# Renumbering and rescheduling the shared PSUM-bank uses in the expert loop, and starting the first gather before the item list is built

A Trainium2 kernel in raw Bass, reviewed for correctness before it was run.

## The reference

~~~python
import math
import jax, jax.numpy as jnp
from jax import lax
import numpy as np
D_MODEL = 1024
BATCH = 1
SEQ = 256
DEPTH = 2
DEC_BATCH = 8
DEC_SEQ = 1
PAST_LEN = 2048
PAGE_SIZE = 128
SSD_EXPAND = 2
D_INNER = SSD_EXPAND * D_MODEL
SSD_HEADDIM = 64
SSD_HEADS = D_INNER // SSD_HEADDIM
SSD_GROUPS = 4
HEADS_PER_GROUP = SSD_HEADS // SSD_GROUPS
D_STATE = 128
CONV_W = 4
CONV_DIM = D_INNER + 2 * SSD_GROUPS * D_STATE
SSD_CHUNK = 128
D_SGU = 2 * D_MODEL
SGU_HEADS = 8
SGU_HEAD_DIM = D_SGU // SGU_HEADS
SGU_CHUNK = 128
D_FF_DENSE = 2816
N_EXPERTS = 8
TOP_K = 2
D_FF_EXPERT = 3584
N_SSD = (DEPTH + 1) // 2
N_SGU = DEPTH // 2
EPS = 1e-5
kernel_name = "hybrid_ssd_chunkmlp_moe_decode_step"
def rmsnorm(x, g):
    xf = x.astype(jnp.float32)
    y = xf * lax.rsqrt(jnp.mean(xf * xf, axis=-1, keepdims=True) + EPS)
    return (y * g.astype(jnp.float32)).astype(x.dtype)
def layernorm(x, g, b):
    xf = x.astype(jnp.float32)
    mu = jnp.mean(xf, axis=-1, keepdims=True)
    var = jnp.mean(jnp.square(xf - mu), axis=-1, keepdims=True)
    y = (xf - mu) * lax.rsqrt(var + EPS) * g.astype(jnp.float32) + b.astype(jnp.float32)
    return y.astype(x.dtype)
def causal_dwconv(xpad, w, b, length):
    out = b + sum(xpad[:, k:k + length] * w[k] for k in range(CONV_W))
    return out
def ssd_chunked(x, dt, a_neg, Bm, Cm):
    b, l = x.shape[:2]
    nc = l // SSD_CHUNK
    q = SSD_CHUNK
    xc = x.reshape(b, nc, q, SSD_GROUPS, HEADS_PER_GROUP, SSD_HEADDIM)
    dtc = dt.reshape(b, nc, q, SSD_GROUPS, HEADS_PER_GROUP)
    Bc = Bm.reshape(b, nc, q, SSD_GROUPS, D_STATE)
    Cc = Cm.reshape(b, nc, q, SSD_GROUPS, D_STATE)
    la_cs = jnp.cumsum(dtc * a_neg.reshape(SSD_GROUPS, HEADS_PER_GROUP), axis=2)
    xdt = xc * dtc[..., None]
    seg = la_cs[:, :, :, None] - la_cs[:, :, None, :]
    causal = jnp.tril(jnp.ones((q, q), dtype=bool))[:, :, None, None]
    decay = jnp.exp(jnp.where(causal, seg, -jnp.inf))
    cb = jnp.einsum('bcign,bcjgn->bcijg', Cc, Bc)
    y_diag = jnp.einsum('bcijgr,bcjgrp->bcigrp', cb[..., None] * decay, xdt)
    decay_to_end = jnp.exp(la_cs[:, :, -1:] - la_cs)
    chunk_states = jnp.einsum('bcjgn,bcjgrp->bcgrpn', Bc, xdt * decay_to_end[..., None])
    chunk_decay = jnp.exp(la_cs[:, :, -1])
    def step(hs, inp):
        st, dec = inp
        return dec[..., None, None] * hs + st, hs
    h0 = jnp.zeros((b, SSD_GROUPS, HEADS_PER_GROUP, SSD_HEADDIM, D_STATE), jnp.float32)
    h_final, h_prev = lax.scan(step, h0, (jnp.moveaxis(chunk_states, 1, 0).astype(jnp.float32),
                                          jnp.moveaxis(chunk_decay, 1, 0)))
    h_prev = jnp.moveaxis(h_prev, 0, 1)
    y_off = jnp.einsum('bcign,bcgrpn->bcigrp', Cc, h_prev) * jnp.exp(la_cs)[..., None]
    y = (y_diag + y_off).reshape(b, l, SSD_HEADS, SSD_HEADDIM)
    return y, h_final.reshape(b, SSD_HEADS, SSD_HEADDIM, D_STATE)
def ssd_recurrent(x, dt, a_neg, Bm, Cm, h0):
    b, l = x.shape[:2]
    xs = x.reshape(b, l, SSD_GROUPS, HEADS_PER_GROUP, SSD_HEADDIM)
    dts = dt.reshape(b, l, SSD_GROUPS, HEADS_PER_GROUP)
    a = a_neg.reshape(SSD_GROUPS, HEADS_PER_GROUP)
    hs0 = h0.reshape(b, SSD_GROUPS, HEADS_PER_GROUP, SSD_HEADDIM, D_STATE).astype(jnp.float32)
    def step(hs, inp):
        xt, dtt, bt, ct = inp
        upd = jnp.einsum('bgn,bgrp->bgrpn', bt, xt * dtt[..., None])
        hs = (jnp.exp(dtt * a)[..., None, None] * hs + upd).astype(jnp.float32)
        yt = jnp.einsum('bgn,bgrpn->bgrp', ct, hs)
        return hs, yt
    tmajor = lambda t: jnp.moveaxis(t, 1, 0)
    h_final, ys = lax.scan(step, hs0, (tmajor(xs), tmajor(dts), tmajor(Bm), tmajor(Cm)))
    y = jnp.moveaxis(ys, 0, 1).reshape(b, l, SSD_HEADS, SSD_HEADDIM)
    return y, h_final.reshape(b, SSD_HEADS, SSD_HEADDIM, D_STATE)
def ssd_mixer(h, conv_prev, ssm_prev, w_in, conv_w, conv_b, dt_bias, a_log, d_skip, gnorm_w, w_out):
    b, L, _ = h.shape
    proj = h @ w_in
    z = proj[..., :D_INNER]
    xbc = proj[..., D_INNER:D_INNER + CONV_DIM]
    dt_raw = proj[..., D_INNER + CONV_DIM:]
    if conv_prev is None:
        conv_prev = jnp.zeros((b, CONV_W - 1, CONV_DIM), xbc.dtype)
    xpad = jnp.concatenate([conv_prev.astype(xbc.dtype), xbc], axis=1)
    new_conv = xpad[:, -(CONV_W - 1):]
    xbc = jax.nn.silu(causal_dwconv(xpad, conv_w, conv_b, L))
    xs = xbc[..., :D_INNER].reshape(b, L, SSD_HEADS, SSD_HEADDIM)
    Bm = xbc[..., D_INNER:D_INNER + SSD_GROUPS * D_STATE].reshape(b, L, SSD_GROUPS, D_STATE)
    Cm = xbc[..., D_INNER + SSD_GROUPS * D_STATE:].reshape(b, L, SSD_GROUPS, D_STATE)
    dt = jax.nn.softplus(dt_raw.astype(jnp.float32) + dt_bias.astype(jnp.float32))
    a_neg = -jnp.exp(a_log.astype(jnp.float32))
    if ssm_prev is None:
        y, new_ssm = ssd_chunked(xs, dt, a_neg, Bm, Cm)
    else:
        y, new_ssm = ssd_recurrent(xs, dt, a_neg, Bm, Cm, ssm_prev)
    y = y + d_skip.astype(jnp.float32)[:, None] * xs.astype(jnp.float32)
    yg = y.reshape(b, L, D_INNER) * jax.nn.silu(z.astype(jnp.float32))
    yg = yg.reshape(b, L, SSD_GROUPS, D_INNER // SSD_GROUPS)
    yg = yg * lax.rsqrt(jnp.mean(yg * yg, axis=-1, keepdims=True) + EPS)
    yg = yg.reshape(b, L, D_INNER) * gnorm_w.astype(jnp.float32)
    return (yg.astype(h.dtype) @ w_out).astype(h.dtype), new_ssm, new_conv
def sgu_mixer(h, w_in, b_in, ln_g, ln_b, w_s, b_s, w_out):
    b, L, _ = h.shape
    uv = jax.nn.gelu(h @ w_in + b_in, approximate=False)
    u, v = uv[..., :D_SGU], uv[..., D_SGU:]
    v = layernorm(v, ln_g, ln_b)
    q = min(L, SGU_CHUNK)
    nc = L // q
    vc = v.reshape(b, nc, q, SGU_HEADS, SGU_HEAD_DIM)
    ws = jnp.tril(w_s[:, :q, :q])
    s = jnp.einsum('gij,bcjgd->bcigd', ws, vc) + jnp.transpose(b_s[:, :q])[None, None, :, :, None]
    y = u * s.reshape(b, L, D_SGU).astype(u.dtype)
    return (y @ w_out).astype(h.dtype), v
def swiglu(h, w_gu, w_down, d_ff):
    gu = h @ w_gu
    return (jax.nn.silu(gu[..., :d_ff]) * gu[..., d_ff:]) @ w_down
def moe_swiglu(h, w_router, w_gu, w_down):
    logits = (h @ w_router).astype(jnp.float32)
    top_v, top_i = lax.top_k(logits, TOP_K)
    gates = jax.nn.softmax(top_v, axis=-1)
    combine = jnp.sum(jax.nn.one_hot(top_i, N_EXPERTS, dtype=jnp.float32) * gates[..., None], axis=-2)
    out = jnp.zeros(h.shape, jnp.float32)
    for e in range(N_EXPERTS):
        out = out + combine[..., e:e + 1] * swiglu(h, w_gu[e], w_down[e], D_FF_EXPERT).astype(jnp.float32)
    return out.astype(h.dtype)
def setup_inputs(seed: int = 0) -> dict:
    key = jax.random.key(seed)
    ks = iter(jax.random.split(key, 40))
    nrm = lambda shape, scale: jax.random.normal(next(ks), shape, jnp.float32) * scale
    d_in_proj = 2 * D_INNER + 2 * SSD_GROUPS * D_STATE + SSD_HEADS
    dt0 = jnp.exp(jax.random.uniform(next(ks), (N_SSD, SSD_HEADS), jnp.float32,
                                     minval=math.log(1e-3), maxval=math.log(1e-1)))
    inp = {
        "x_prompt": nrm((BATCH, SEQ, D_MODEL), 1.0),
        "x_sample": nrm((DEC_BATCH, DEC_SEQ, D_MODEL), 1.0),
        "state_ssm": nrm((N_SSD, DEC_BATCH, SSD_HEADS, SSD_HEADDIM, D_STATE), 0.1),
        "state_conv": nrm((N_SSD, DEC_BATCH, CONV_W - 1, CONV_DIM), 1.0),
        "norm_mix": 1.0 + nrm((DEPTH, D_MODEL), 0.05),
        "norm_ffn": 1.0 + nrm((DEPTH, D_MODEL), 0.05),
        "norm_final": 1.0 + nrm((D_MODEL,), 0.05),
        "ssd_w_in": nrm((N_SSD, D_MODEL, d_in_proj), D_MODEL ** -0.5),
        "ssd_conv_w": nrm((N_SSD, CONV_W, CONV_DIM), CONV_W ** -0.5),
        "ssd_conv_b": nrm((N_SSD, CONV_DIM), 0.02),
        "ssd_dt_bias": dt0 + jnp.log(-jnp.expm1(-dt0)),
        "ssd_a_log": jnp.log(jax.random.uniform(next(ks), (N_SSD, SSD_HEADS), jnp.float32, minval=1.0, maxval=16.0)),
        "ssd_d": 1.0 + nrm((N_SSD, SSD_HEADS), 0.1),
        "ssd_gnorm": 1.0 + nrm((N_SSD, D_INNER), 0.05),
        "ssd_w_out": nrm((N_SSD, D_INNER, D_MODEL), D_INNER ** -0.5),
        "sgu_w_in": nrm((N_SGU, D_MODEL, 2 * D_SGU), D_MODEL ** -0.5),
        "sgu_b_in": nrm((N_SGU, 2 * D_SGU), 0.02),
        "sgu_ln_g": 1.0 + nrm((N_SGU, D_SGU), 0.05),
        "sgu_ln_b": nrm((N_SGU, D_SGU), 0.02),
        "sgu_w_s": nrm((N_SGU, SGU_HEADS, SGU_CHUNK, SGU_CHUNK), SGU_CHUNK ** -0.5),
        "sgu_b_s": 1.0 + nrm((N_SGU, SGU_HEADS, SGU_CHUNK), 0.1),
        "sgu_w_out": nrm((N_SGU, D_SGU, D_MODEL), D_SGU ** -0.5),
        "ffn_w_gu": nrm((N_SSD, D_MODEL, 2 * D_FF_DENSE), D_MODEL ** -0.5),
        "ffn_w_down": nrm((N_SSD, D_FF_DENSE, D_MODEL), D_FF_DENSE ** -0.5),
        "moe_w_router": nrm((N_SGU, D_MODEL, N_EXPERTS), D_MODEL ** -0.5),
        "moe_w_gu": nrm((N_SGU, N_EXPERTS, D_MODEL, 2 * D_FF_EXPERT), D_MODEL ** -0.5),
        "moe_w_down": nrm((N_SGU, N_EXPERTS, D_FF_EXPERT, D_MODEL), D_FF_EXPERT ** -0.5),
    }
    return inp
def reference(x_prompt, x_sample, state_ssm, state_conv, norm_mix, norm_ffn, norm_final,
              ssd_w_in, ssd_conv_w, ssd_conv_b, ssd_dt_bias, ssd_a_log, ssd_d, ssd_gnorm, ssd_w_out,
              sgu_w_in, sgu_b_in, sgu_ln_g, sgu_ln_b, sgu_w_s, sgu_b_s, sgu_w_out,
              ffn_w_gu, ffn_w_down, moe_w_router, moe_w_gu, moe_w_down):
    hp, hs = x_prompt, x_sample
    ssm_p, conv_p, ssm_s, conv_s, v_s = [], [], [], [], []
    for i in range(DEPTH):
        j = i // 2
        a_p, a_s = rmsnorm(hp, norm_mix[i]), rmsnorm(hs, norm_mix[i])
        if i % 2 == 0:
            prm = (ssd_w_in[j], ssd_conv_w[j], ssd_conv_b[j], ssd_dt_bias[j], ssd_a_log[j],
                   ssd_d[j], ssd_gnorm[j], ssd_w_out[j])
            yp, sp, cp = ssd_mixer(a_p, None, None, *prm)
            ys, ss, cs = ssd_mixer(a_s, state_conv[j], state_ssm[j], *prm)
            ssm_p.append(sp); conv_p.append(cp); ssm_s.append(ss); conv_s.append(cs)
        else:
            prm = (sgu_w_in[j], sgu_b_in[j], sgu_ln_g[j], sgu_ln_b[j], sgu_w_s[j], sgu_b_s[j], sgu_w_out[j])
            yp, _ = sgu_mixer(a_p, *prm)
            ys, vs = sgu_mixer(a_s, *prm)
            v_s.append(vs)
        hp = hp + yp
        hs = hs + ys
        a_p, a_s = rmsnorm(hp, norm_ffn[i]), rmsnorm(hs, norm_ffn[i])
        if i % 2 == 0:
            hp = hp + swiglu(a_p, ffn_w_gu[j], ffn_w_down[j], D_FF_DENSE)
            hs = hs + swiglu(a_s, ffn_w_gu[j], ffn_w_down[j], D_FF_DENSE)
        else:
            hp = hp + moe_swiglu(a_p, moe_w_router[j], moe_w_gu[j], moe_w_down[j])
            hs = hs + moe_swiglu(a_s, moe_w_router[j], moe_w_gu[j], moe_w_down[j])
    y_prompt = rmsnorm(hp, norm_final)
    y_sample = rmsnorm(hs, norm_final)
    return (y_prompt, y_sample, jnp.stack(ssm_p), jnp.stack(conv_p), jnp.stack(ssm_s), jnp.stack(conv_s), jnp.stack(v_s))
_drawn_inputs = setup_inputs
def setup_inputs(seed=0):
    import zlib
    import numpy as np
    out = dict(_drawn_inputs(seed))
    spreads = {}
    factors = {'sgu_ln_b': 2.849}
    for name, (base, spread) in spreads.items():
        noise = np.random.default_rng([zlib.crc32(name.encode()), seed]).standard_normal(out[name].shape)
        drawn = base * np.exp(spread * noise) if base else spread * noise
        out[name] = __import__('jax').numpy.asarray(drawn.astype(out[name].dtype))
    for name, factor in factors.items():
        out[name] = (out[name] * factor).astype(out[name].dtype)
    return out
~~~

## The kernel before

This version passed the check below.

Parts that the change does not touch are left out, as marked.

~~~python
from contextlib import ExitStack
import concourse.bass as bass
from concourse import mybir
F32 = mybir.dt.float32
F32R = mybir.dt.float32r
I32 = mybir.dt.int32
ALU = mybir.AluOpType
ACT = mybir.ActivationFunctionType
AX = mybir.AxisListType.X
P = 128
D = 1024
DT = D // P
NP_ = 256
NS = 8
T = NP_ + NS
ROWS = [P, P, NS]
DI = 2048
IT = DI // P
H = 32
G = 4
CD = 3072
CT = CD // P
FF = 2816
FT = FF // P
E = 8
FE = 3584
ET = FE // P
CAP = 128
CHUNKS = -(-T // CAP)
MORE = E * (CHUNKS - 1)
ITEMS = E + MORE + 1
SLOT = 2048
RAW = 8
RING = 7
SSD_RING = 2
SHARE = 1536
PARTS = 3
ETILES = 42
SB = 3
EPS = 1e-5
FAR = 10000.0
class Order:
    def __init__(self, eng, sem):
        self.eng, self.sem, self.n, self.base = eng, sem, 0, 0
    def did(self, ins):
        ins.then_inc(self.sem, 1)
        self.n += 1
    def settle(self, but=0):
        self.eng.wait_ge(self.sem, self.base + (self.n - but))
def hybrid_step(nc, i, o):
    ctx = ExitStack()
    with ctx:
        sems = {}
        def S(name):
            if name not in sems:
                sems[name] = ctx.enter_context(nc.semaphore(name))
            return sems[name]
        def sb(name, shape, dt=F32):
            return ctx.enter_context(nc.sbuf_tensor(name, shape, dt))
# ... lines 60 to 68 left out
        V = sb("V", [P, 240])
# ... lines 70 to 72 left out
        psum = [ctx.enter_context(nc.psum_tensor(f"bank{b}", [P, 512], F32)) for b in range(8)]
        BASE = nc.sbuf_base
        A_AT, AHL_AT, ARENA_AT = BASE, BASE + 8448, BASE + 8448 + 16896
        END = nc.sbuf_usable_end
# ... lines 77 to 86 left out
        ARENA = (END - ARENA_AT) // 4
# ... lines 88 to 96 left out
        NM = [0, 8]
        NF = [16, 24]
        NFIN, GN, CB_, LG, LB = 32, 40, 56, 80, 96
        CW, BI = 112, 208
        NORM = [NM[0], NF[0], NM[1], NF[1], NFIN]
# ... lines 102 to 138 left out
        LAT = r.take(256)[0:H, :]
# ... lines 140 to 188 left out
        GT = r2.take(T)
        Sm = r2.take(3 * CAP).rearrange("p (n c) -> p n c", n=3)
        SG = r2.take(3 * CAP).rearrange("p (n c) -> p n c", n=3)
# ... lines 192 to 201 left out
        Q = r.take(3 * (E + MORE)).rearrange("p (n s) -> p n s", n=3)
        gw2 = r.take(3 * MORE).rearrange("p (n s) -> p n s", n=3)
        OJ = r.take((MORE + 1) * MORE).rearrange("p (j s) -> p j s", s=MORE)
        OX = r.take((MORE + 1) * MORE).rearrange("p (j s) -> p j s", s=MORE)
# ... lines 206 to 213 left out
        XO = [16, 17, 18, 19, 20, 21, 22, 23] + list(range(16))
# ... lines 215 to 218 left out
        SSD_TILES = len(dense)
# ... lines 220 to 236 left out
        ND = len(dense)
# ... lines 238 to 255 left out
        def split_2(eng, n, pool=False):
            q = place[n][0] if n < ND else eslot[n - ND][0]
            size = dense[n][1] * dense[n][2] if n < ND else SLOT
            cut = 0 if n < SSD_TILES else size * SHARE // SLOT
            c = slice(cut, size) if pool else slice(0, cut)
            if pool and n > SSD_TILES:
                eng.wait_ge(S("part2"), n - SSD_TILES)
            eng.wait_ge(S("part1"), n + 1)
            eng.tensor_tensor(part[:, n % PARTS, 1, c], raw_w[:, q, c], part[:, n % PARTS, 0, c].bitcast(F32),
                              ALU.subtract).then_inc(S("part2_pool" if pool else "part2"), 1)
        def split_done(eng, n):
            eng.wait_ge(S("part2_pool"), n + 1)
            if n >= SSD_TILES:
                eng.wait_ge(S("part2"), n - SSD_TILES + 1)
        gu = i["moe_w_gu"][0]
        dn = i["moe_w_down"][0]
        ED = ND - SSD_TILES
        HTR = [0, 10, 11, 12, 13, 14, 17]
        SP, GA, USES = 1, 15, 18
        block = ctx.enter_context(nc.Block())
        nk = range(DT)
        def bcast(ap, shape):
            return ap.to_broadcast(shape)
        def col1(k):
            return ident[0:H, k:k + 1].to_broadcast((H, P))
        @block.sync
        def _(sp):
            sp.dma_start(xtok[:, 0:2, :], i["x_prompt"][0].rearrange("(n p) d -> p n d", p=P)).then_inc(S("x_in"), 16)
            sp.dma_start(xtok[0:NS, 2, :], i["x_sample"].rearrange("b s d -> (b s) d")).then_inc(S("x_in"), 16)
            sp.dma_start(wdt, w_in[:, :, DI + CD:DI + CD + H]).then_inc(S("wdt_in"), 16)
            for n, (src, kt, width) in enumerate(dense):
                q, _, prev = place[n]
                if prev is not None:
                    split_done(sp, prev)
                elif n >= SSD_TILES:
# ... lines 291 to 318 left out
            with sp.Fori(1, E) as e:
                expert(e, e)
            sp.wait_ge(S("items_ready"), 1)
            n_items = sp.value_load(iti[0:1, ITEMS:ITEMS + 1], min_val=E, max_val=E + MORE)
            with sp.If(n_items > E):
# ... lines 324 to 332 left out
        def _(pool):
# ... lines 334 to 343 left out
            pool.affine_select(out=before[:, :], in_=before[:, :], compare_op=ALU.is_gt, fill=0.0, base=0,
                               pattern=[[1, P]], channel_multiplier=-1).then_inc(S("consts"), 1)
            pool.iota(ioti[:, :], pattern=[[1, P]], base=0, channel_multiplier=0).then_inc(S("iota"), 1)
            sd = i["ssd_d"].rearrange("o (t w) -> o w t", w=2)
            for w in range(2):
                pool.dma_start(dcol[64 * w:64 * w + 64, :], sd[:, w, :].to_broadcast((64, IT)), allow_slow_non_contiguous=True).then_inc(S("cols_in"), 16)
            pool.dma_start(w00, i["sgu_w_s"][:, :, 0, 0].to_broadcast((P, 8)), allow_slow_non_contiguous=True).then_inc(S("cols_in"), 16)
            pool.dma_start(b00, i["sgu_b_s"][:, :, 0].to_broadcast((P, 8)), allow_slow_non_contiguous=True).then_inc(S("cols_in"), 16)
            pool.dma_start(o[5][0, :, 0:2, :], i["state_conv"][0, :, 1:3, :]).then_inc(S("conv_out"), 16)
            h_in = i["state_ssm"][0].rearrange("b (t w) q n -> t (w q) b n", w=2)
# ... lines 354 to 399 left out
            pool.wait_ge(S("v_out"), 16)
            pool.wait_ge(S("items_ready"), 1)
            n_items = pool.value_load(iti[0:1, ITEMS:ITEMS + 1], min_val=E, max_val=E + MORE)
            with pool.Fori(0, n_items) as item:
# ... lines 404 to 412 left out
        def _(act):
# ... lines 414 to 422 left out
            act.dma_start(crow, i["state_conv"][0].rearrange("b k n -> (b k) n")).then_inc(S("crow_in"), 16)
            act.dma_start(dtb, i["ssd_dt_bias"].rearrange("o h -> h o"), allow_slow_non_contiguous=True).then_inc(S("dtw_in"), 16)
            act.dma_start(alog, i["ssd_a_log"].rearrange("o h -> h o"), allow_slow_non_contiguous=True).then_inc(S("dtw_in"), 16)
            act.wait_ge(S("vec_tr"), 1)
            act.activation(V[:, :], psum[5][:, 0:240], ACT.Copy).then_inc(S("vec_ready"), 1)
            def norm(n, before_, ahead=lambda m: None):
                for m in range(DT):
                    ahead(m)
# ... lines 431 to 562 left out
            for n in range(2 * IT):
# ... lines 564 to 566 left out
                act.wait_ge(S("sgu"), n + 1)
                dst = (vT if n < IT else uT)[:, t, :]
                c = BI + (IT + t if n < IT else t)
                act.activation(dst, psum[n % 2][:, 0:T], ACT.Gelu, bias=V[:, c:c + 1]).then_inc(S("gelu"), 1)
                if n >= IT:
# ... lines 572 to 574 left out
            act.wait_ge(S("vms_ready"), 1)
            act.activation(rs[:, 1, :], rs[:, 0, :], ACT.Sqrt).then_inc(S("vroot_ready"), 1)
            for t in range(IT):
                act.wait_ge(S("gated_u"), t + 1)
                act.activation(uh[:, t, :], uT[:, t, :], ACT.Copy).then_inc(S("u1"), 1)
            act.wait_ge(S("vnew_ready"), 4)
            act.dma_start(o[6].rearrange("o b s d -> (o b s) d"), vnew).then_inc(S("v_out"), 16)
            act.wait_ge(S("u2"), IT)
            act.dma_start(wr, i["moe_w_router"][0].rearrange("(k p) e -> p k e", p=P)).then_inc(S("wr_in"), 16)
            norm(3, 2 * IT, lambda m: split_1(act, U0 + 16 + m + 2))
            act.wait_ge(S("diff_ready"), 1)
            act.activation(ed, ed, ACT.Exp).then_inc(S("ediff_ready"), 1)
            act.wait_ge(S("items_ready"), 1)
            n_items = act.value_load(iti[0:1, ITEMS:ITEMS + 1], min_val=E, max_val=E + MORE)
            for half in range(2):
                act.wait_ge(S("m_mm"), half + 1)
                act.activation(xh[:, 4 * half:4 * half + 4, :].rearrange("p m c -> p (m c)"), psum[6 + half][:, :],
                               ACT.Copy).then_inc(S("m1"), 1)
            with act.Fori(0, n_items) as item:
                def first_part(use, out):
                    act.wait_ge(S("m_mm"), item * USES + (2 + use + 1))
                    act.activation(out.rearrange("p m c -> p (m c)"), psum[6 + use % 2][:, :], ACT.Copy).then_inc(S("m1"), 1)
                for s_ in range(ETILES):
                    n = (s_ + 2) % ETILES
                    q, landed_ = eslot[n]
                    act.wait_ge(S(f"w{q}"), item * (ETILES // RING * 16) + (landed_ + (ETILES // RING * 16 if n < 2 else 0)))
                    act.wait_ge(S("w_used"), item * ETILES + (s_ + 1))
                    act.activation(part[:, n % PARTS, 0, :], raw_w[:, q, :], ACT.Copy).then_inc(S("part1"), 1)
                    if s_ % 4 == 0 and 4 <= s_ <= 28:
                        j = s_ // 4 - 1
                        if j >= 2:
                            act.wait_ge(S("e_h"), item * 7 + (j - 1))
                        act.activation(es[:, j % 2, :], psum[2 * (j % 2)][:, :], ACT.Silu).then_inc(S("e_silu"), 1)
                    if s_ % 4 == 0 and 8 <= s_ <= 28:
                        j = s_ // 4 - 2
                        first_part(HTR[j], hEh[:, 4 * j:4 * j + 4, :])
                    if s_ == 28:
                        for half in range(2):
                            first_part(GA + half, xh[:, 4 * half:4 * half + 4, :])
                    if s_ == 29:
                        first_part(HTR[6], hEh[:, 24:28, :])
                act.wait_ge(S("w_used"), item * ETILES + (ETILES + 1))
                for half in range(2):
                    act.activation(yt[:, 512 * half:512 * half + 512], psum[4 + half][:, :], ACT.Copy).then_inc(S("e_y"), 1)
            norm(4, 2 * IT)
        @block.tensor
        def _(pe):
            mm, tr = pe.matmul, pe.transpose
            pe.wait_ge(S("consts"), 3)
            pe.wait_ge(S("v_in"), 16 * 11)
            tr(psum[5][:, 0:112], vrow[0:112, 0, :], ident[0:112, 0:112])
            tr(psum[5][:, 112:240], vrow[:, 1, :], ident[:, :]).then_inc(S("vec_tr"), 1)
            pe.wait_ge(S("x_in"), 32)
            for m in nk:
                if m >= 2:
                    pe.wait_ge(S("x_ready"), m - 1)
                for n in range(3):
                    ins = tr(psum[m % 2][:, P * n:P * n + ROWS[n]], xtok[0:ROWS[n], n, P * m:P * m + P],
                             ident[0:ROWS[n], 0:ROWS[n]])
                ins.then_inc(S("x_tr"), 1)
            pe.wait_ge(S("crow_in"), 16)
# ... lines 636 to 648 left out
            def product(out, w, x, start, stop):
                mm(out, w[0], x[0], start=start, stop=False)
                mm(out, w[1], x[0], start=False, stop=False)
                return mm(out, w[0], x[1], start=False, stop=stop)
            def dense_tile(bank, w, c, x, start=True, stop=True, k0=0, ready=lambda k: None):
                kt = w[0].shape[1]
                for k in range(kt):
# ... lines 656 to 675 left out
            for n in range(CT):
# ... lines 677 to 683 left out
                if n == 7:
# ... lines 685 to 687 left out
                    for c in range(2):
                        tr(psum[6][:, 64 + H * c:64 + H * c + H], LAT[:, P * c:P * c + P], ident[0:H, 0:H])
                    mm(psum[6][:, P:P + 64], ones[0:H, :], dle, start=True, stop=True).then_inc(S("dtk_tr"), 1)
                if n == 9:
                    pe.wait_ge(S("spread_ready"), 1)
                    mm(psum[6][:, 256:512], halves, dspr, start=True, stop=True).then_inc(S("sexp_mm"), 1)
                if n == 10:
                    pe.wait_ge(S("xbc_ready"), 8)
# ... lines 696 to 729 left out
            for t in range(IT + 1):
# ... lines 731 to 757 left out
                if t < IT:
                    if t % 4 == 0:
# ... lines 760 to 762 left out
                        pe.wait_ge(S("misc_free"), misc - 1)
                        mm(psum[5 + misc % 2][:, :], Btok[:, 0, gs], xsf[:, 0, :], start=True, stop=True).then_inc(S("misc"), 1)
                        misc += 1
                        pe.wait_ge(S("misc_free"), misc - 1)
# ... lines 767 to 789 left out
            for q in range(6):
                pe.wait_ge(S("misc_free"), misc - (1 if q else 0))
                for k in range(4):
                    ins = tr(psum[5 + misc % 2][0:11, P * k:P * k + P], tail[:, 4 * q + k, :], ident[:, :])
                ins.then_inc(S("misc"), 1)
                misc += 1
            def out_proj(n0, per, x, ready, n, before_):
                xbase = DT * n
                for m in nk:
                    if m >= 2:
                        pe.wait_ge(S("x_ready"), xbase + m - 1)
                    for c in range(per):
                        w = weight(n0 + per * m + c)
                        kt = w[0].shape[1]
                        ins = dense_tile(m % 2, w, 0, x, start=(c == 0), stop=(c == per - 1), k0=kt * c,
                                         ready=lambda k: pe.wait_ge(S(ready), kt * c + k + 1) if m == 0 else None)
                    ins.then_inc(S("o_mm"), 1)
                    if m:
# ... lines 808 to 852 left out
            pe.wait_ge(S("sq_ready"), 3 * DT + 2 * IT)
            mm(psum[6][:, 0:T], ones[:, :], sq[:, 1, :], start=False, stop=True).then_inc(S("sq_used"), 1)
            pe.wait_ge(S("wsT_ready"), 2)
            for t in range(IT):
# ... lines 857 to 884 left out
            for n in range(3):
                for half in range(2):
# ... lines 887 to 889 left out
                    for k in range(4):
                        m = 4 * half + k
                        ins = tr(psum[half][0:ROWS[n], P * k:P * k + P], aT[:, m, P * n:P * n + ROWS[n]], ident[:, :])
                    ins.then_inc(S("atok_tr"), 1)
            pe.wait_ge(S("mask_ready"), 1)
            for n in range(4):
                for q in range(min(n + 1, 3)):
                    ins = mm(psum[5][:, 8 * n:8 * n + 8], (before if q == n else ones)[:, :], msk[:, q, :],
                             start=(q == 0), stop=(q == min(n, 2)))
            ins.then_inc(S("ranks"), 1)
            def gather(free):
                for half in range(2):
                    free(half)
                    for k in range(4):
                        m = 4 * half + k
                        for n in range(3):
                            ins = mm(psum[6 + (half + GA) % 2][:, CAP * k:CAP * k + CAP],
                                     atok[0:ROWS[n], n, P * m:P * m + P], Sm[0:ROWS[n], n, :],
                                     start=(n == 0), stop=(n == 2))
                    ins.then_inc(S("m_mm"), 1)
            def turn_gates(item, u0):
                pe.wait_ge(S("m_free"), item * USES + (u0 + 1))
                for n in range(3):
                    ins = tr(psum[6 + u0 % 2][:, P * n:P * n + ROWS[n]], SG[0:ROWS[n], n, :], ident[0:ROWS[n], 0:ROWS[n]])
                ins.then_inc(S("m_mm"), 1)
            def spread(item, u0, m):
                if m == 0:
                    pe.wait_ge(S("e_y"), item * 2 + 2)
                pe.wait_ge(S("m_free"), item * USES + (u0 + 1 + m + (1 if m else 2)))
                mm(psum[6 + (u0 + 1 + m) % 2][:, 0:T], yt[:, P * m:P * m + P], GT, start=True, stop=True).then_inc(S("m_mm"), 1)
            pe.wait_ge(S("atok_ready"), 6)
            pe.nop().then_inc(S("w_used"), 1)
            pe.wait_ge(S("s_ready"), 1)
            for half in range(2):
                for k in range(4):
                    m = 4 * half + k
                    for n in range(3):
                        ins = mm(psum[6 + half][:, CAP * k:CAP * k + CAP], atok[0:ROWS[n], n, P * m:P * m + P],
                                 Sm[0:ROWS[n], n, :], start=(n == 0), stop=(n == 2))
                ins.then_inc(S("m_mm"), 1)
            pe.wait_ge(S("items_ready"), 1)
            n_items = pe.value_load(iti[0:1, ITEMS:ITEMS + 1], min_val=E, max_val=E + MORE)
            with pe.Fori(0, n_items) as item:
                def tile(s_):
                    pe.wait_ge(S("part2"), item * ETILES + (ED + s_ + 1))
                    pe.wait_ge(S("part2_pool"), item * ETILES + (ND + s_ + 1))
                    return [part[:, s_ % PARTS, u, :].rearrange("p (k n) -> p k n", k=4 if s_ < 28 else 2) for u in range(2)]
                def turn(j):
                    u = HTR[j]
                    pe.wait_ge(S("e_h"), item * 7 + (j + 1))
                    pe.wait_ge(S("m_free"), item * USES + (u + 1))
                    for k in range(4):
                        ins = tr(psum[6 + u % 2][:, P * k:P * k + P], hx[:, j % 2, P * k:P * k + P], ident[:, :])
                    ins.then_inc(S("m_mm"), 1)
                pe.wait_ge(S("x2"), item * 2 + 2)
                for j in range(7):
                    if j >= 2:
                        pe.wait_ge(S("e_h"), item * 7 + (j - 1))
                    for u in range(2):
                        for half in range(2):
                            w = tile(4 * j + 2 * u + half)
                            for k in range(4):
                                x = [v[:, 4 * half + k, :] for v in (xh, xl)]
                                out = psum[2 * (j % 2) + u][:, :]
                                mm(out, x[0], w[0][:, k, :], start=(half == 0 and k == 0), stop=False)
                                mm(out, x[0], w[1][:, k, :], start=False, stop=False)
                                ins = mm(out, x[1], w[0][:, k, :], start=False, stop=(half == 1 and k == 3))
                            ins.then_inc(S("w_used"), 1)
                            if j == 2:
                                spread(item, SP, 4 * u + 2 * half)
                                spread(item, SP, 4 * u + 2 * half + 1)
                    if j:
                        turn(j - 1)
                    if j == 1:
                        turn_gates(item, SP)
                pe.wait_ge(S("s_ready"), item + 2)
                gather(lambda half: pe.wait_ge(S("m_free"), item * USES + (GA + half + 1)))
                turn(6)
                for q in range(14):
                    w = tile(28 + q)
                    for kk in range(2):
                        kf = 2 * q + kk
                        if kf % 4 == 0:
                            pe.wait_ge(S("h2"), item * 7 + (kf // 4 + 1))
                        for half in range(2):
                            out = psum[4 + half][:, :]
                            c = slice(512 * half, 512 * half + 512)
                            mm(out, hEh[:, kf, :], w[0][:, kk, c], start=(kf == 0), stop=False)
                            mm(out, hEh[:, kf, :], w[1][:, kk, c], start=False, stop=False)
                            ins = mm(out, hEl[:, kf, :], w[0][:, kk, c], start=False, stop=(kf == ET - 1))
                    ins.then_inc(S("w_used"), 1)
            turn_gates(n_items, 0)
            for m in nk:
                spread(n_items, 0, m)
            for m in nk:
                sum_square(4, 2 * IT, m)
            for n in range(3):
                for half in range(2):
                    u = 2 * n + half
                    if u >= 2:
                        pe.wait_ge(S("yrow_ready"), u - 1)
                    for k in range(4):
                        m = 4 * half + k
                        if u < 2:
                            pe.wait_ge(S("a_ready"), 4 * DT + m + 1)
                        ins = tr(psum[half][0:ROWS[n], P * k:P * k + P], aT[:, m, P * n:P * n + ROWS[n]], ident[:, :])
                    ins.then_inc(S("yrow_tr"), 1)
        @block.vector
        def _(dve):
            own = Order(dve, S("dve_own"))
            tt, ts, stt = dve.tensor_tensor, dve.tensor_scalar, dve.scalar_tensor_tensor
            def step(ins):
                own.did(ins)
                own.settle()
            for m in nk:
                dve.wait_ge(S("x_tr"), m + 1)
# ... lines 1006 to 1008 left out
            def inverse(root, bank, width):
                ts(rs[:, 0, :], psum[bank][:, 0:T], 1.0 / width, EPS, ALU.mult, ALU.add).then_inc(S(root[0]), 1)
                dve.wait_ge(S(root[1]), root[2])
                step(dve.reciprocal(rs[:, 0, :], rs[:, 1, :]))
# ... lines 1013 to 1033 left out
            dve.wait_ge(S("vec_tr"), 1)
            dve.nop().then_inc(S("start_over"), 1)
            dve.wait_ge(S("dtw_in"), 32)
            dve.wait_ge(S("dt_mm"), 1)
            step(ts(dtT, psum[6][0:H, 0:T], dtb, None, ALU.add))
            step(stt(out=dtw, in0=dtT, scalar=-1.0, in1=dtT, op0=ALU.mult, op1=ALU.max))
            dve.nop().then_inc(S("dt_abs"), 1)
            dve.wait_ge(S("a_exp"), 1)
            step(ts(aneg, aneg, -1.0, None, ALU.mult))
            def conv(n):
# ... lines 1044 to 1059 left out
                own.settle()
                dve.nop().then_inc(S("conv_done"), 1)
            def xdt(q):
                dve.wait_ge(S("xtr"), q + 1)
# ... lines 1064 to 1067 left out
            for n in range(CT):
                conv(n)
                if n == 4:
# ... lines 1071 to 1083 left out
                    own.settle()
                    dve.nop().then_inc(S("dsx_dt"), 1)
                    dve.nop().then_inc(S("dt_ready"), 1)
                if n == 8:
                    dve.wait_ge(S("dtk_tr"), 1)
# ... lines 1089 to 1093 left out
                    step(tt(wend[:, 1, :], le[:, H:2 * H], wend[:, 0, :], ALU.add))
                    dve.nop().then_inc(S("dtk_ready"), 1)
                    dve.nop().then_inc(S("wend_in"), 1)
                    idh = ident[0:H, 0:H]
                    own.did(dve.tensor_reduce(hsel, idh.rearrange("p (t w) -> p w t", w=2), AX, ALU.add))
# ... lines 1099 to 1105 left out
                    own.settle()
                    dve.nop().then_inc(S("spread_ready"), 1)
                if n == 9:
                    dve.wait_ge(S("sexp_mm"), 1)
                    dve.tensor_copy(sexp, psum[6][:, 256:512].rearrange("p (t w b) -> p t w b", t=IT, w=2)
                                    ).then_inc(S("sexp_ready"), 1)
                    dve.nop().then_inc(S("sexp_ready"), 1)
                if n == 10:
                    for half in range(2):
# ... lines 1115 to 1118 left out
                if n >= 13:
                    xdt(n - 13)
            dve.nop().then_inc(S("tail_ready"), 1)
            for q in range(11, IT):
                xdt(q)
# ... lines 1124 to 1132 left out
            def segments(t):
# ... lines 1134 to 1141 left out
                own.settle()
                dve.nop().then_inc(S("seg_ready"), 1)
            segments(0)
            for t in range(IT):
# ... lines 1146 to 1172 left out
                step(stt(out=xbc[:, t, NP_:T], in0=xbc[:, t, NP_:T], scalar=dcol[:, t:t + 1], in1=ys,
                         op0=ALU.mult, op1=ALU.add))
                dve.nop().then_inc(S("y_sample"), 1)
            y_out(IT - 1)
            dve.wait_ge(S("y_done"), IT)
# ... lines 1178 to 1197 left out
            dve.wait_ge(S("misc_free"), 34)
            dve.nop().then_inc(S("ncv_ready"), 1)
            dve.nop().then_inc(S("ssd_over"), 1)
            def residual(n, ahead):
                for m in nk:
# ... lines 1203 to 1242 left out
            for t in range(IT):
                own.did(stt(out=vT[:, t, :], in0=vT[:, t, :], scalar=V[:, LG + t:LG + t + 1], in1=rs[:, 0, :],
                            op0=ALU.mult, op1=ALU.mult))
                own.settle()
                ts(vT[:, t, :], vT[:, t, :], V[:, LB + t:LB + t + 1], None, ALU.add).then_inc(S("vn_ready"), 1)
                if t:
                    dve.wait_ge(S("vtr"), t)
# ... lines 1250 to 1258 left out
            for t in range(IT + 1):
                if t < IT:
# ... lines 1261 to 1270 left out
                    dve.wait_ge(S("ssm_used"), t + 1)
                    dve.nop().then_inc(S("gated_u"), 1)
                if t:
                    dve.wait_ge(S("u1"), t)
# ... lines 1275 to 1277 left out
            norm(3, 2 * IT)
            dve.wait_ge(S("iota"), 1)
            own.did(dve.tensor_copy(iota, ioti[:, :]))
            own.did(dve.memset(L, 0.0))
# ... lines 1282 to 1306 left out
            own.settle()
            dve.nop().then_inc(S("diff_ready"), 1)
            step(tt(msk, msk, valid.unsqueeze(2).to_broadcast(wide), ALU.mult))
            dve.nop().then_inc(S("mask_ready"), 1)
            for u in range(6):
                n, half = u // 2, u % 2
                dve.wait_ge(S("atok_tr"), u + 1)
                dve.tensor_copy(atok[0:ROWS[n], n, 512 * half:512 * half + 512], psum[half][0:ROWS[n], :]).then_inc(S("atok_ready"), 1)
            dve.wait_ge(S("ediff_ready"), 1)
            step(ts(den, ed, 1.0, None, ALU.add))
# ... lines 1317 to 1319 left out
            own.did(tt(eq, oh2, g2.unsqueeze(2).to_broadcast(wide), ALU.mult))
            own.settle()
            step(tt(gw, gw, eq, ALU.add))
            for k in range(MORE // E):
                own.did(dve.tensor_copy(gw2[:, :, E * k:E * k + E], gw))
            own.did(dve.tensor_copy(Gall[:, :, 0:E], gw))
            dve.wait_ge(S("ranks"), 1)
            rk = psum[5][:, 0:24].rearrange("p (n e) -> p n e", n=3)
            for k in range(CHUNKS):
                step(ts(pos, rk, FAR - CAP * k, None, ALU.add))
                step(tt(pos, pos, msk, ALU.mult))
                step(ts(Q[:, :, E * k:E * k + E], pos, -FAR, None, ALU.add))
            own.did(dve.tensor_copy(Aall[:, :, 0:E], Q[:, :, 0:E]))
            for k in range(1, CHUNKS):
                own.did(ts(pres[:, E * (k - 1):E * k], psum[5][:, 24:32], float(CAP * k) + 0.5, None, ALU.is_gt))
            own.settle()
            step(dve.tensor_tensor_scan(OX[:, 0, :], incl, pres, float(E), ALU.mult, ALU.add))
            own.did(tt(incl, OX[:, 0, :], pres, ALU.mult))
            own.did(dve.tensor_copy(iti[0:1, ITEMS:ITEMS + 1], OX[0:1, 0, MORE - 1:MORE]))
            own.settle()
            step(ts(incl, incl, -1.0, None, ALU.add))
            jw = (P, MORE + 1, MORE)
            step(tt(OJ, iota[:, E:E + MORE + 1].unsqueeze(2).to_broadcast(jw), incl.unsqueeze(1).to_broadcast(jw), ALU.is_equal))
            own.did(dve.tensor_copy(itf[:, 0:E], iota[:, 0:E]))
            for src, dst in [(ev, itf[:, E:ITEMS])] + [(Q[:, n, E:E + MORE], Aall[:, n, E:ITEMS]) for n in range(3)] \
                    + [(gw2[:, n, :], Gall[:, n, E:ITEMS]) for n in range(3)]:
                step(tt(OX, OJ, src.unsqueeze(1).to_broadcast(jw), ALU.mult))
                step(dve.tensor_reduce(dst, OX, AX, ALU.add))
            step(dve.tensor_copy(iti[0:1, 0:ITEMS], itf[0:1, :]))
            own.did(dve.memset(yt, 0.0))
            own.settle()
            def chosen(j):
                for n in range(3):
                    ins = ts(Sm[:, n, :], iota, Aall[:, n, bass.ds(j, 1)], None, ALU.is_equal)
                    own.did(ins)
            chosen(0)
            own.settle()
            dve.nop().then_inc(S("s_ready"), 1)
            dve.nop().then_inc(S("e_y"), 2)
            dve.nop().then_inc(S("items_ready"), 1)
            n_items = dve.value_load(iti[0:1, ITEMS:ITEMS + 1], min_val=E, max_val=E + MORE)
            for half in range(2):
                dve.wait_ge(S("m1"), half + 1)
                tt(xl[:, 4 * half:4 * half + 4, :].rearrange("p m c -> p (m c)"), psum[6 + half][:, :],
                   xh[:, 4 * half:4 * half + 4, :].rearrange("p m c -> p (m c)").bitcast(F32),
                   ALU.subtract).then_inc(S("x2"), 1)
            dve.wait_ge(S("x2"), 2)
            dve.nop().then_inc(S("m_free"), 2)
            def take_gates(item, u0):
                dve.wait_ge(S("m_mm"), item * USES + (2 + u0 + 1))
                dve.tensor_copy(GT, psum[6 + u0 % 2][:, 0:T]).then_inc(S("m_free"), 1)
            def spread(item, u0, m):
                u = u0 + 1 + m
                dve.wait_ge(S("m_mm"), item * USES + (2 + u + 1))
                tt(xT[:, m, :], xT[:, m, :], psum[6 + u % 2][:, 0:T], ALU.add).then_inc(S("m_free"), 1)
            before_loop = own.n
            STEPS = 6 + 9
            with dve.Fori(0, n_items) as item:
                own.base, own.n = item * STEPS + before_loop, 0
                def second_part(use, nth, out, first, sem):
                    dve.wait_ge(S("m1"), item * 9 + (2 + nth + 1))
                    own.did(tt(out.rearrange("p m c -> p (m c)"), psum[6 + use % 2][:, :],
                               first.rearrange("p m c -> p (m c)").bitcast(F32), ALU.subtract))
                    own.settle()
                    dve.nop().then_inc(S("m_free"), 1)
                    dve.nop().then_inc(S(sem), 1)
                for s_ in range(ETILES):
                    n = (s_ + 2) % ETILES
                    q, _ = eslot[n]
                    dve.wait_ge(S("part1"), item * ETILES + (ND + s_ + 2 + 1))
                    tt(part[:, n % PARTS, 1, 0:SHARE], raw_w[:, q, 0:SHARE], part[:, n % PARTS, 0, 0:SHARE].bitcast(F32),
                       ALU.subtract).then_inc(S("part2"), 1)
                    if 9 <= s_ <= 12:
                        spread(item, SP, 2 * (s_ - 9))
                        spread(item, SP, 2 * (s_ - 9) + 1)
                    if s_ % 4 == 0 and 4 <= s_ <= 28:
                        j = s_ // 4 - 1
                        dve.wait_ge(S("e_silu"), item * 7 + (j + 1))
                        tt(hx[:, j % 2, :], es[:, j % 2, :], psum[2 * (j % 2) + 1][:, :], ALU.mult).then_inc(S("e_h"), 1)
                    if s_ % 4 == 0 and 8 <= s_ <= 28:
                        j = s_ // 4 - 2
                        second_part(HTR[j], j, hEl[:, 4 * j:4 * j + 4, :], hEh[:, 4 * j:4 * j + 4, :], "h2")
                    if s_ == 8:
                        take_gates(item, SP)
                    if s_ == 14:
                        for n in range(3):
                            own.did(ts(SG[:, n, :], iota, Aall[:, n, bass.ds(item, 1)],
                                       Gall[:, n, bass.ds(item, 1)], ALU.is_equal, ALU.mult))
                        chosen(item + 1)
                        own.settle()
                        dve.nop().then_inc(S("s_ready"), 1)
                    if s_ == 28:
                        for half in range(2):
                            c = slice(4 * half, 4 * half + 4)
                            second_part(GA + half, 6 + half, xl[:, c, :], xh[:, c, :], "x2")
                    if s_ == 29:
                        second_part(HTR[6], 8, hEl[:, 24:28, :], hEh[:, 24:28, :], "h2")
                assert own.n == STEPS, own.n
            take_gates(n_items, 0)
            for m in nk:
                spread(n_items, 0, m)
            dve.wait_ge(S("m_free"), n_items * USES + (2 + 9))
            dve.nop().then_inc(S("x_ready"), DT)
            norm(4, 2 * IT)
            for u in range(6):
                n, half = u // 2, u % 2
                dve.wait_ge(S("yrow_tr"), u + 1)
                dve.tensor_copy(yrow[0:ROWS[n], n, 512 * half:512 * half + 512], psum[half][0:ROWS[n], :]).then_inc(S("yrow_ready"), 1)
            dve.wait_ge(S("yrow_ready"), 6)
            dve.nop().then_inc(S("y_stored"), 1)
_OUTS = [(1, 256, 1024), (8, 1, 1024), (1, 1, 32, 64, 128), (1, 1, 3, 3072), (1, 8, 32, 64, 128), (1, 8, 3, 3072), (1, 8, 1, 2048)]
_INS = ["x_prompt", "x_sample", "state_ssm", "state_conv", "norm_mix", "norm_ffn", "norm_final",
        "ssd_w_in", "ssd_conv_w", "ssd_conv_b", "ssd_dt_bias", "ssd_a_log", "ssd_d", "ssd_gnorm", "ssd_w_out",
        "sgu_w_in", "sgu_b_in", "sgu_ln_g", "sgu_ln_b", "sgu_w_s", "sgu_b_s", "sgu_w_out",
        "ffn_w_gu", "ffn_w_down", "moe_w_router", "moe_w_gu", "moe_w_down"]
def kernel(**inputs):
# ... lines 1436 to 1441 left out
    for name in _INS:
        a = _np.ascontiguousarray(inputs[name])
        arrays[f"in_{name}_dram"] = a
        ins[name] = nc.dram_tensor(f"in_{name}_dram", a.shape, _mybir.dt.from_np(a.dtype), kind="ExternalInput").ap()
    outs = [nc.dram_tensor(f"out_{n}_dram", s, _mybir.dt.float32, kind="ExternalOutput").ap() for n, s in enumerate(_OUTS)]
# ... lines 1447 to 1450 left out
~~~

## The change

The expert loop shares banks 6 and 7 among the gate transpose, the hidden transposes, the scatter products and the next gather, as 18 numbered uses per item. The change makes the gate transpose use 0, right after the first hidden block, so that `GT` is ready well before the scatter. It has the vector engine drain the scatter before its next weight split, and delays the last hidden transpose until two down-projection tiles have run. Before the loop, the selection matrix for item 0 is built as soon as its ranks are known, so the first gather and its copy to `xh` overlap the rest of the routing arithmetic.

~~~diff
--- before.py
+++ after.py
@@ -269,10 +269,9 @@
                 eng.wait_ge(S("part2"), n - SSD_TILES + 1)
         gu = i["moe_w_gu"][0]
         dn = i["moe_w_down"][0]
         ED = ND - SSD_TILES
-        HTR = [0, 10, 11, 12, 13, 14, 17]
-        SP, GA, USES = 1, 15, 18
+        GATES, HTR, SP, GA, USES = 0, [1, 10, 11, 12, 13, 14, 17], 2, 15, 18
         block = ctx.enter_context(nc.Block())
         nk = range(DT)
         def bcast(ap, shape):
             return ap.to_broadcast(shape)
@@ -583,14 +582,14 @@
             act.dma_start(wr, i["moe_w_router"][0].rearrange("(k p) e -> p k e", p=P)).then_inc(S("wr_in"), 16)
             norm(3, 2 * IT, lambda m: split_1(act, U0 + 16 + m + 2))
             act.wait_ge(S("diff_ready"), 1)
             act.activation(ed, ed, ACT.Exp).then_inc(S("ediff_ready"), 1)
-            act.wait_ge(S("items_ready"), 1)
-            n_items = act.value_load(iti[0:1, ITEMS:ITEMS + 1], min_val=E, max_val=E + MORE)
             for half in range(2):
                 act.wait_ge(S("m_mm"), half + 1)
                 act.activation(xh[:, 4 * half:4 * half + 4, :].rearrange("p m c -> p (m c)"), psum[6 + half][:, :],
                                ACT.Copy).then_inc(S("m1"), 1)
+            act.wait_ge(S("items_ready"), 1)
+            n_items = act.value_load(iti[0:1, ITEMS:ITEMS + 1], min_val=E, max_val=E + MORE)
             with act.Fori(0, n_items) as item:
                 def first_part(use, out):
                     act.wait_ge(S("m_mm"), item * USES + (2 + use + 1))
                     act.activation(out.rearrange("p m c -> p (m c)"), psum[6 + use % 2][:, :], ACT.Copy).then_inc(S("m1"), 1)
@@ -610,9 +609,9 @@
                         first_part(HTR[j], hEh[:, 4 * j:4 * j + 4, :])
                     if s_ == 28:
                         for half in range(2):
                             first_part(GA + half, xh[:, 4 * half:4 * half + 4, :])
-                    if s_ == 29:
+                    if s_ == 30:
                         first_part(HTR[6], hEh[:, 24:28, :])
                 act.wait_ge(S("w_used"), item * ETILES + (ETILES + 1))
                 for half in range(2):
                     act.activation(yt[:, 512 * half:512 * half + 512], psum[4 + half][:, :], ACT.Copy).then_inc(S("e_y"), 1)
@@ -906,18 +905,19 @@
                             ins = mm(psum[6 + (half + GA) % 2][:, CAP * k:CAP * k + CAP],
                                      atok[0:ROWS[n], n, P * m:P * m + P], Sm[0:ROWS[n], n, :],
                                      start=(n == 0), stop=(n == 2))
                     ins.then_inc(S("m_mm"), 1)
-            def turn_gates(item, u0):
-                pe.wait_ge(S("m_free"), item * USES + (u0 + 1))
+            def turn_gates(item):
+                pe.wait_ge(S("m_free"), item * USES + (GATES + 1))
                 for n in range(3):
-                    ins = tr(psum[6 + u0 % 2][:, P * n:P * n + ROWS[n]], SG[0:ROWS[n], n, :], ident[0:ROWS[n], 0:ROWS[n]])
+                    ins = tr(psum[6 + GATES % 2][:, P * n:P * n + ROWS[n]], SG[0:ROWS[n], n, :], ident[0:ROWS[n], 0:ROWS[n]])
                 ins.then_inc(S("m_mm"), 1)
             def spread(item, u0, m):
+                u = u0 + m
                 if m == 0:
                     pe.wait_ge(S("e_y"), item * 2 + 2)
-                pe.wait_ge(S("m_free"), item * USES + (u0 + 1 + m + (1 if m else 2)))
-                mm(psum[6 + (u0 + 1 + m) % 2][:, 0:T], yt[:, P * m:P * m + P], GT, start=True, stop=True).then_inc(S("m_mm"), 1)
+                pe.wait_ge(S("m_free"), item * USES + max(u + 1, 2 + GATES + 1))
+                mm(psum[6 + u % 2][:, 0:T], yt[:, P * m:P * m + P], GT, start=True, stop=True).then_inc(S("m_mm"), 1)
             pe.wait_ge(S("atok_ready"), 6)
             pe.nop().then_inc(S("w_used"), 1)
             pe.wait_ge(S("s_ready"), 1)
             for half in range(2):
@@ -959,13 +959,12 @@
                                 spread(item, SP, 4 * u + 2 * half)
                                 spread(item, SP, 4 * u + 2 * half + 1)
                     if j:
                         turn(j - 1)
-                    if j == 1:
-                        turn_gates(item, SP)
+                    else:
+                        turn_gates(item)
                 pe.wait_ge(S("s_ready"), item + 2)
                 gather(lambda half: pe.wait_ge(S("m_free"), item * USES + (GA + half + 1)))
-                turn(6)
                 for q in range(14):
                     w = tile(28 + q)
                     for kk in range(2):
                         kf = 2 * q + kk
@@ -977,11 +976,13 @@
                             mm(out, hEh[:, kf, :], w[0][:, kk, c], start=(kf == 0), stop=False)
                             mm(out, hEh[:, kf, :], w[1][:, kk, c], start=False, stop=False)
                             ins = mm(out, hEl[:, kf, :], w[0][:, kk, c], start=False, stop=(kf == ET - 1))
                     ins.then_inc(S("w_used"), 1)
-            turn_gates(n_items, 0)
+                    if q == 1:
+                        turn(6)
+            turn_gates(n_items)
             for m in nk:
-                spread(n_items, 0, m)
+                spread(n_items, 1, m)
             for m in nk:
                 sum_square(4, 2 * IT, m)
             for n in range(3):
                 for half in range(2):
@@ -1332,8 +1333,14 @@
             own.did(dve.tensor_copy(Aall[:, :, 0:E], Q[:, :, 0:E]))
             for k in range(1, CHUNKS):
                 own.did(ts(pres[:, E * (k - 1):E * k], psum[5][:, 24:32], float(CAP * k) + 0.5, None, ALU.is_gt))
             own.settle()
+            def chosen(j):
+                for n in range(3):
+                    own.did(ts(Sm[:, n, :], iota, Aall[:, n, bass.ds(j, 1)], None, ALU.is_equal))
+            chosen(0)
+            own.settle()
+            dve.nop().then_inc(S("s_ready"), 1)
             step(dve.tensor_tensor_scan(OX[:, 0, :], incl, pres, float(E), ALU.mult, ALU.add))
             own.did(tt(incl, OX[:, 0, :], pres, ALU.mult))
             own.did(dve.tensor_copy(iti[0:1, ITEMS:ITEMS + 1], OX[0:1, 0, MORE - 1:MORE]))
             own.settle()
@@ -1347,15 +1354,8 @@
                 step(dve.tensor_reduce(dst, OX, AX, ALU.add))
             step(dve.tensor_copy(iti[0:1, 0:ITEMS], itf[0:1, :]))
             own.did(dve.memset(yt, 0.0))
             own.settle()
-            def chosen(j):
-                for n in range(3):
-                    ins = ts(Sm[:, n, :], iota, Aall[:, n, bass.ds(j, 1)], None, ALU.is_equal)
-                    own.did(ins)
-            chosen(0)
-            own.settle()
-            dve.nop().then_inc(S("s_ready"), 1)
             dve.nop().then_inc(S("e_y"), 2)
             dve.nop().then_inc(S("items_ready"), 1)
             n_items = dve.value_load(iti[0:1, ITEMS:ITEMS + 1], min_val=E, max_val=E + MORE)
             for half in range(2):
@@ -1364,13 +1364,13 @@
                    xh[:, 4 * half:4 * half + 4, :].rearrange("p m c -> p (m c)").bitcast(F32),
                    ALU.subtract).then_inc(S("x2"), 1)
             dve.wait_ge(S("x2"), 2)
             dve.nop().then_inc(S("m_free"), 2)
-            def take_gates(item, u0):
-                dve.wait_ge(S("m_mm"), item * USES + (2 + u0 + 1))
-                dve.tensor_copy(GT, psum[6 + u0 % 2][:, 0:T]).then_inc(S("m_free"), 1)
+            def take_gates(item):
+                dve.wait_ge(S("m_mm"), item * USES + (2 + GATES + 1))
+                dve.tensor_copy(GT, psum[6 + GATES % 2][:, 0:T]).then_inc(S("m_free"), 1)
             def spread(item, u0, m):
-                u = u0 + 1 + m
+                u = u0 + m
                 dve.wait_ge(S("m_mm"), item * USES + (2 + u + 1))
                 tt(xT[:, m, :], xT[:, m, :], psum[6 + u % 2][:, 0:T], ALU.add).then_inc(S("m_free"), 1)
             before_loop = own.n
             STEPS = 6 + 9
@@ -1385,23 +1385,23 @@
                     dve.nop().then_inc(S(sem), 1)
                 for s_ in range(ETILES):
                     n = (s_ + 2) % ETILES
                     q, _ = eslot[n]
+                    if s_ == 4:
+                        take_gates(item)
+                    if 9 <= s_ <= 12:
+                        spread(item, SP, 2 * (s_ - 9))
+                        spread(item, SP, 2 * (s_ - 9) + 1)
                     dve.wait_ge(S("part1"), item * ETILES + (ND + s_ + 2 + 1))
                     tt(part[:, n % PARTS, 1, 0:SHARE], raw_w[:, q, 0:SHARE], part[:, n % PARTS, 0, 0:SHARE].bitcast(F32),
                        ALU.subtract).then_inc(S("part2"), 1)
-                    if 9 <= s_ <= 12:
-                        spread(item, SP, 2 * (s_ - 9))
-                        spread(item, SP, 2 * (s_ - 9) + 1)
                     if s_ % 4 == 0 and 4 <= s_ <= 28:
                         j = s_ // 4 - 1
                         dve.wait_ge(S("e_silu"), item * 7 + (j + 1))
                         tt(hx[:, j % 2, :], es[:, j % 2, :], psum[2 * (j % 2) + 1][:, :], ALU.mult).then_inc(S("e_h"), 1)
                     if s_ % 4 == 0 and 8 <= s_ <= 28:
                         j = s_ // 4 - 2
                         second_part(HTR[j], j, hEl[:, 4 * j:4 * j + 4, :], hEh[:, 4 * j:4 * j + 4, :], "h2")
-                    if s_ == 8:
-                        take_gates(item, SP)
                     if s_ == 14:
                         for n in range(3):
                             own.did(ts(SG[:, n, :], iota, Aall[:, n, bass.ds(item, 1)],
                                        Gall[:, n, bass.ds(item, 1)], ALU.is_equal, ALU.mult))
@@ -1411,14 +1411,14 @@
                     if s_ == 28:
                         for half in range(2):
                             c = slice(4 * half, 4 * half + 4)
                             second_part(GA + half, 6 + half, xl[:, c, :], xh[:, c, :], "x2")
-                    if s_ == 29:
+                    if s_ == 30:
                         second_part(HTR[6], 8, hEl[:, 24:28, :], hEh[:, 24:28, :], "h2")
                 assert own.n == STEPS, own.n
-            take_gates(n_items, 0)
+            take_gates(n_items)
             for m in nk:
-                spread(n_items, 0, m)
+                spread(n_items, 1, m)
             dve.wait_ge(S("m_free"), n_items * USES + (2 + 9))
             dve.nop().then_inc(S("x_ready"), DT)
             norm(4, 2 * IT)
             for u in range(6):
~~~

## The check

The check is the build for the chip, then a run in the instruction-level simulator with its race detector on. The run must end, and the outputs must be finite and agree with the reference within bounds. The ways it can end:

A. it passes
B. a data race: two accesses to the same memory (SBUF, PSUM or DRAM) that nothing orders, a PSUM bank conflict among them
C. a semaphore race: a wait that different increments can meet, or an increment or clear that is not ordered with a wait and can change what the wait sees
D. deadlock or hang: instructions wait on each other for ever, whether the build finds the cycle, the simulator stops, or the run times out
E. NaN or inf turns up in an output or on the way
F. wrong values: finite, but they differ from the reference by more than the check allows
G. a read of memory that was never written or still holds another tile's data, or an access out of bounds
H. the build refuses the kernel: no space, an operand or instruction that the hardware rules do not allow, or a check of the builder such as low-precision accumulation
I. the chip stops the program with an error

## The review, before the run

**Use numbering.** Use u sits in bank `6 + u % 2`. Its fill brings `m_mm` to item\*18+2+u+1, and its bank is free at `m_free` ≥ item\*18+u+1.
- PE order is gates 0, `turn(0)` 1, spreads 2..9, turns 10..14, gather 15 and 16, `turn(6)` 17.
- DVE frees in the same order: `take_gates` at s_=4 (0), s_=8 (1), s_=9..12 (2..9), s_=12 (10), s_=16/20/24/28 (11..14), s_=28 (15, 16), s_=30 (17).
- `m1` order is HTR[0..5], GA, GA+1, HTR[6], which matches `nth` 0..8. ACT and DVE both moved the last one to s_=30.

**Bank reuse across trips.** Use 0 (bank 6) waits for item\*18+1, which is use 16 of the previous item. Use 1 (bank 7) waits for item\*18+2, which is use 17. At item 0 the pre-loop `m_free` of 2 covers both.

**GT.** PE reads it after `max(u + 1, 2 + GATES + 1)`. For u=2 that is 3, so use 0 has been taken. The tail starts at u=1 and also waits for 3. The previous item's spreads were drained through `m_mm` before `GT` is rewritten.

**SG.** DVE writes it at s_=14, and PE passes `s_ready` ≥ item+2 before the gather, so the next trip's transpose is ordered. The rewrite follows `take_gates` at s_=4, which waited for that transpose. At item 0 the old code also transposed `SG` before the loop's first write to it. Its earlier content is still ordered by `items_ready`, and `yt` is zero.

**Deadlock, s_=4.** `take_gates` needs PE tiles 0..3, split by s_=1. Use 16 was freed in the previous trip.

**Deadlock, s_=9..12.** The spread now comes before the split of tile s_+2.
- At s_=9, PE needs tile 8 (split at s_=6) and use 1 freed (s_=8).
- At s_=10, 11 and 12, PE needs tiles 9, 10 and 11, split at s_=7, 8 and 9. Each spread pair needs only the pair that DVE drained one step earlier.
- No cycle exists.

**Deadlock, s_=28..30.** Gather half 1 needs use 14 freed, which DVE does at s_=28 before it waits for the gather. `turn(6)` follows tile 29 (split at s_=27). It needs `e_h` 7 and use 15, both at s_=28. ACT at s_=30 needs tile 29 used. `h2` ≥ 7 is first needed at q=12, by which time only s_=30 is required.

**Buffers hx, hEh, xh.** `hx[:, 0]` from j=6 is next written at s_=4 of the following trip, after use 17 was read. `xh` is rewritten only after `m_mm` of use 15, behind every gate/up matmul.

**Tail.** One gate use and eight spreads give 9, matching `n_items * USES + (2 + 9)`. `STEPS` is still 3+3+9.

**Early chosen(0).** `Aall[:, :, 0:E]` is copied and `own.settle()` runs before it. A second settle precedes the `s_ready` nop. The `psum[5]` rank reads also come before `s_ready`. ACT still waits for `items_ready` before `value_load`.

**Least trusted place.** `Sm` and `xh` are now live while DVE still writes `OX`, `OJ`, `incl`, `itf`, `Aall` and `Gall`. If the arena laid `Sm` or `xh` over that scratch, this would be a race or bad values. `Sm` comes from `r2` and `Q`, `gw2`, `OJ`, `OX` from `r`, which suggests separate regions, but the definitions of `xh` and of both regions are not shown. `atok` already had to survive the routing arithmetic. Moving the ACT copies drops ordering against those DVE instructions.

**Numerics and build.** The arithmetic is the same and no operand shape changes.

A 79%, B 8%, C 2%, D 4%, E 1%, F 4%, G 1%, H 1%, I 0%.

Forecast: A

## The result

The version passed the check.

## Which parts matter

Each of these was run through the same check:

- the change without its part at lines 910 to 983 (from `def turn_gates(item, u0):`) of the kernel before: deadlocked ("DeadlockException: Deadlock detected! / simulate(): machine quiescent with 7 timeline(s) still parked — deadlock: /   core 0 I-12377: parked on SemWait { wait: SyncWait { sync_type: semaphore, id: 196, ant_name: Some("m_mm"), wait_mode: sem_ge_reg, wait_value: None, wait_reg: Some("DVE_tmp_12374") }, receive_overhead_ns: 7 }")
- the change without its part at lines 1336 to 1357 (from `step(dve.tensor_tensor_scan(OX[:, 0, :], incl, pres, float(E), ALU.mul`) of the kernel before: passed the check

## Why

**Gate transpose against the weight splits.** The vector engine reaches `take_gates(item)` at `s_ == 4`, before it splits tile 6 and before it raises `e_h` for block 0. In the first trip it waits for `m_mm` ≥ 3, and the gather before the loop left the count at 2. In the tensor engine's code, `turn_gates(item)` now follows block 0, which is tiles 0 to 3. Tile 3 is split at `s_ == 1`, so the transpose needs nothing that DVE still withholds.

The run without the tensor-engine part shows the slip. The old order is tiles 4 to 7, then `turn(0)`, then the gate transpose. The gate transpose there thus stands after `tile(6)`, which waits for `part2` ≥ ED + 7 in the first trip. That increment stands after `take_gates` in DVE's code. PE waits for the split and DVE waits for `m_mm`, so neither moves. `turn(0)`, which there would give the next `m_mm`, stands after `tile(6)` too and also needs the first `e_h`, which stands later still. The tool text names a wait on `m_mm` with the register `DVE_tmp_12374`, which fits. It prints one of seven parked timelines, so the trip and the tile come from the count.

**Numbers of the shared uses.** In the printed code only PE raises `m_mm` and only DVE raises `m_free`, each in code order. A fill of use u waits for item\*18 + u + 1, which is the release of use u − 2 on the same bank. Uses 0 and 1 fall back on uses 16 and 17 of the previous trip, or on the `m_free` of 2 given before the loop. DVE releases 0, 1, 2 to 9, 10, 11 to 14, 15 and 16, 17, which is PE's filling order.

**Scatter before the split.** DVE now drains the scatter ahead of its next split. At `s_ == 9` PE needs tile 8, split at `s_ == 6`, and use 1, freed at `s_ == 8`. The next three steps need tiles 9, 10 and 11, split at 7, 8 and 9, and the pair drained one step before.

**`GT` in the tail.** The tail scatter starts at use 1, where u + 1 is only 2. The term `2 + GATES + 1` in `max(u + 1, 2 + GATES + 1)` raises the wait to 3, after `take_gates`. Without it PE could read `GT` while DVE writes it (not run). Inside the loop the first scatter is use 2 and both terms give 3.

**Last hidden transpose.** `turn(6)` follows tile 29. ACT and DVE take use 17 at `s_ == 30`, and its `h2` is first needed at `q == 12`. Had they stayed at 29, the count shows a longer wait but no cycle, since tile 29 is split at `s_ == 27` (not run).

**Early `chosen(0)`.** `own.settle()` stands between the copy into `Aall[:, :, 0:E]` and `chosen(0)`, and another stands before the `s_ready` increment. Without the first, DVE would read `Aall` unordered with its own write (not run). The run that put this part back passed, so correctness does not depend on its early place.

**Not settled.** No timing is shown, so the gain from either move is unknown. The arena layout is left out, and only the passing run shows that `Sm` and `xh` do not clash with the routing scratch. `turn_gates` in the first trip reads `SG` before the loop writes it; a zero `yt` hides old contents only if they are finite, which again rests on the passing run.

## On a chip

The simulator pass does not show that the new order is faster on a chip, and no run shown measures time. On a chip, banks 6 and 7 rest on the semaphore counts alone, because the Trainium skill's page "PSUM — Partial Sum Buffer" says that hardware does not arbitrate two engines on one bank and quadrant but reports a collision. The order of increments rests on the code, and nothing shown is a chip run.

## The review in hindsight

The forecast was right. The deciding step was the count at `s_=4`: "`take_gates` needs PE tiles 0..3, split by s_=1." By the count, this is the place where the run with the old tensor-engine order deadlocked, and the same count gives the cause: with the transpose after block 1, PE needs tile 6 while DVE holds its split.

The second useful step was to write out the order in which PE fills and DVE frees all 18 uses. It showed the numbering consistent on three engines, with the bank of each use following from its parity.

The place named as least trusted, `Sm` and `xh` live during the routing arithmetic, turned out sound in the run. The review could not close it because the definitions of `xh` and of the two regions are not printed, and it gave that doubt a small chance. The run with `chosen(0)` put back also passed, so the early start was not needed for the result. No real flaw stands in the review.

## What to carry to other kernels

When a wait moves earlier in one engine's code, list the work that the engine withholds until the wait is met, and check that the producer can reach its increment without that work. When uses of a shared counter are renumbered, recount every engine's fills, waits and releases together: here the new numbers and vector-engine order with the old tensor-engine part deadlocked. The Trainium skill's page "PSUM — Partial Sum Buffer" says to guard by bank and quadrant, so the count must show that the previous use of the same bank was released.
